# A change to a kernel

A Trainium2 kernel in Tile. Each change is traced through the code before it is run; then its result is given, and at the end why.

## The inputs

From the reference program:

~~~python
D_MODEL = 1024
BATCH = 1
SEQ = 256
DEPTH = 2
DEC_BATCH = 8
DEC_SEQ = 4
PAST_LEN = 2048
PAGE_SIZE = 128
EPS = 1e-6
FFN_DIM = 2816
GLA_HEADS = 4
GLA_DK_TOTAL = D_MODEL // 2
GLA_DV_TOTAL = D_MODEL
GLA_DK = GLA_DK_TOTAL // GLA_HEADS
GLA_DV = GLA_DV_TOTAL // GLA_HEADS
GLA_GATE_RANK = 16
GLA_TAU = 16.0
GLA_CHUNK = 64
SSM_INNER = 2 * D_MODEL
SSM_HEADDIM = 64
SSM_HEADS = SSM_INNER // SSM_HEADDIM
SSM_GROUPS = 4
SSM_DSTATE = 128
SSM_CHUNK = 64
CONV_W = 4
CONV_DIM = SSM_INNER + 2 * SSM_GROUPS * SSM_DSTATE
IN_SPLITS = (GLA_DK_TOTAL, GLA_DK_TOTAL, GLA_DV_TOTAL, GLA_DV_TOTAL, GLA_GATE_RANK,
             SSM_INNER, CONV_DIM, SSM_HEADS, D_MODEL, D_MODEL)
IN_DIM = sum(IN_SPLITS)
kernel_name = "hybrid_gla_ssd_macaron_step"
_drawn_inputs = setup_inputs
def setup_inputs(seed: int = 0) -> dict:
    key = jax.random.key(seed)
    ks = iter(jax.random.split(key, 32))
    def nrm(shape, scale):
        return jax.random.normal(next(ks), shape, jnp.float32) * scale
    def gain(shape):
        return 1.0 + nrm(shape, 0.02)
    Ld = DEPTH
    dt0 = jnp.exp(jax.random.uniform(next(ks), (Ld, SSM_HEADS), jnp.float32,
                                     np.log(1e-3), np.log(1e-1)))
    dt_bias = dt0 + jnp.log(-jnp.expm1(-dt0))
    a_log = jnp.log(jax.random.uniform(next(ks), (Ld, SSM_HEADS), jnp.float32, 1.0, 16.0))
    return {
        "x_prompt": nrm((BATCH, SEQ, D_MODEL), 1.0),
        "x_sample": nrm((DEC_BATCH, DEC_SEQ, D_MODEL), 1.0),
        "state_gla": nrm((Ld, DEC_BATCH, GLA_HEADS, GLA_DK, GLA_DV), 1.0),
        "state_ssm": nrm((Ld, DEC_BATCH, SSM_HEADS, SSM_HEADDIM, SSM_DSTATE), 0.1),
        "state_conv": nrm((Ld, DEC_BATCH, CONV_W - 1, CONV_DIM), 1.0),
        "norm_ffn1": gain((Ld, D_MODEL)),
        "w_ffn1_gu": nrm((Ld, D_MODEL, 2 * FFN_DIM), D_MODEL ** -0.5),
        "w_ffn1_down": nrm((Ld, FFN_DIM, D_MODEL), FFN_DIM ** -0.5),
        "norm_mix": gain((Ld, D_MODEL)),
        "w_in": nrm((Ld, D_MODEL, IN_DIM), D_MODEL ** -0.5),
        "w_gla_a2": nrm((Ld, GLA_GATE_RANK, GLA_DK_TOTAL), GLA_GATE_RANK ** -0.5),
        "b_gla_a2": nrm((Ld, GLA_DK_TOTAL), 0.1),
        "gla_norm": gain((Ld, GLA_DV_TOTAL)),
        "conv_w": nrm((Ld, CONV_W, CONV_DIM), CONV_W ** -0.5),
        "conv_b": nrm((Ld, CONV_DIM), 0.02),
        "dt_bias": dt_bias,
        "a_log": a_log,
        "d_skip": gain((Ld, SSM_HEADS)),
        "ssm_norm": gain((Ld, SSM_INNER)),
        "w_proj_gla": nrm((Ld, GLA_DV_TOTAL, D_MODEL), GLA_DV_TOTAL ** -0.5),
        "w_proj_ssm": nrm((Ld, SSM_INNER, D_MODEL), SSM_INNER ** -0.5),
        "w_out": nrm((Ld, D_MODEL, D_MODEL), D_MODEL ** -0.5),
        "norm_ffn2": gain((Ld, D_MODEL)),
        "w_ffn2_gu": nrm((Ld, D_MODEL, 2 * FFN_DIM), D_MODEL ** -0.5),
        "w_ffn2_down": nrm((Ld, FFN_DIM, D_MODEL), FFN_DIM ** -0.5),
        "norm_final": gain((D_MODEL,)),
    }
def setup_inputs(seed=0):
    import zlib
    import numpy as np
    out = dict(_drawn_inputs(seed))
    spreads = {}
    factors = {'norm_ffn1': 3.518,
     'gla_norm': 23.657,
     'd_skip': 16.33,
     'ssm_norm': 14.269,
     'norm_ffn2': 5.475,
     'norm_final': 7.865}
    for name, (base, spread) in spreads.items():
        noise = np.random.default_rng([zlib.crc32(name.encode()), seed]).standard_normal(out[name].shape)
        drawn = base * np.exp(spread * noise) if base else spread * noise
        out[name] = __import__('jax').numpy.asarray(drawn.astype(out[name].dtype))
    for name, factor in factors.items():
        out[name] = (out[name] * factor).astype(out[name].dtype)
    return out
~~~

## The kernel

This version passes the check below. Parts that the changes do not touch are left out, as marked.

~~~python
from contextlib import ExitStack
import numpy as np
import concourse.bass as bass
import concourse.tile as tile
from concourse import mybir
from concourse._compat import with_exitstack
F32 = mybir.dt.float32
F32R = mybir.dt.float32r
AF = mybir.ActivationFunctionType
ALU = mybir.AluOpType
PSUM = bass.MemoryType.PSUM
DRAM = bass.MemoryType.DRAM
D = 1024
KD = 8
DEPTH = 2
SEQ = 256
NS = 8
DS = 4
NSAMP = NS * DS
NT = SEQ + NSAMP
FFN = 2816
KF = 22
EPS = 1e-6
O_Q, O_K, O_V, O_G, O_ALR, O_Z, O_XBC, O_DT, O_GA, O_GB = (
    0, 512, 1024, 2048, 3072, 3088, 5136, 8208, 8240, 9264)
NB = SEQ + 3 + NS * 7
NCV = NB - 3
T1_BUFS = 4
KM_BUFS = 4
MASK_AHEAD = 3
LAG = 1
SH_DVE = (1,)
GST_BUFS = 12
GLA_AHEAD = 7
SCRATCH = 1024
# ... lines 36 to 38 left out
def _constants():
    p = np.arange(128)[:, None]
    f = np.arange(128)[None, :]
    ident = (p == f)
    tri = (f >= p)
    ones = np.ones((128, 128))
    suf = (p > f)
    mid = np.where(f >= 64, (p >= 64) & (p <= f), 0).astype(float) - np.where(f < 64, (p > f) & (p <= 63), 0)
    mid = np.concatenate([mid, (p <= 63), np.ones((128, 1))], 1) / 16.0
    r = p % 32
    c32 = np.arange(32)[None, :]
    ms = np.concatenate([(r // 4 == c32 // 4) & (c32 >= r), r // 4 == np.arange(8)[None, :]], 1) / 16.0
    tok = lambda a: 8 * (a // 32) + a % 8
    rep = lambda a: a % 32 // 8
    n, c = tok(p), rep(p)
    seq8 = (n // 4 == np.arange(8)[None, :])
    bt = (c == 0) & (n // 4 == c32 // 4) & (c32 >= n)
    btc = (c < 2) & (n // 4 == c32 // 4) & (c32 >= n)
    sel = (c == 2) & (n == c32)
    bt4 = (c == 0) & (n // 4 == tok(f) // 4) & (n <= tok(f))
    bsuf4 = (c == 0) & (n // 4 == tok(f) // 4) & (n > tok(f))
    pk = np.concatenate([c == 0, c == 1, -1.0 * (c >= 2), -1.0 * (c % 2 == 1), -1.0 * (p % 32 == 1)], 1)
    pair = (p // 2 == np.arange(16)[None, :])
    par = (p % 2 == f // 64)
    parc = (p % 2 == rep(f))
    parts = dict(ident=ident, pair=pair, tri=tri, ones=ones, seq8=seq8, btc=btc, sel=sel, pk=pk,
                 par=par, parc=parc, suf=suf, mid=mid, ms=ms, bt=bt, bt4=bt4, bsuf4=bsuf4)
    off, cols = {}, 0
    for k, v in parts.items():
        off[k] = (cols, v.shape[1])
        cols += v.shape[1]
    arr = np.concatenate([np.asarray(v, np.float32) for v in parts.values()], 1)
    return np.ascontiguousarray(arr), off
CONSTS, COFF = _constants()
NKEEP = COFF["par"][0]
def bcast(ap, axis, n):
    a = ap.unsqueeze(axis)
    s = list(a.shape)
    s[axis] = n
    return a.to_broadcast(s)
@with_exitstack
def tile_hybrid_step(
# ... lines 81 to 86 left out
):
    nc = tc.nc
    V, A, G, T = nc.vector, nc.scalar, nc.gpsimd, nc.tensor
    cst = ctx.enter_context(tc.tile_pool(name="cst", bufs=1))
    wpool = ctx.enter_context(tc.tile_pool(name="wpool", bufs=3))
    res = ctx.enter_context(tc.tile_pool(name="res", bufs=1))
    tmp = ctx.enter_context(tc.tile_pool(name="tmp", bufs=1))
    dram = ctx.enter_context(tc.tile_pool(name="dram", bufs=2, space=DRAM))
    ps = ctx.enter_context(tc.tile_pool(name="ps", bufs=1, space=PSUM))
    def psg():
        return ps.tile([128, NT], F32, name="psg", tag="g", bufs=3)
    turn = [0]
    def psf():
        turn[0] = (turn[0] + 1) % 7
        return psg() if turn[0] % 2 else ps.tile([128, 512], F32, name="psg", tag="t", bufs=4)[:, 0:NT]
    def pst(n=512):
        return ps.tile([128, n], F32, name="pst", tag="t", bufs=4)
    def t1(n=NT):
        return tmp.tile([128, NCV], F32, name="t1", tag="t1", bufs=T1_BUFS)[:, 0:n]
    call = cst.tile([128, NKEEP], F32, name="call")
    C = {k: call[:, o:o + n] for k, (o, n) in COFF.items() if o < NKEEP}
    nc.sync.dma_start(out=call[:, 0:128], in_=consts[:, 0:128])
    ident, ones = C["ident"], C["ones"]
    def cz_put(eng, dst, src):
        eng.tensor_copy(out=dst[:, 0:264].rearrange("p (h x) -> p h x", x=132)[:, :, 0:128].rearrange(
            "p h (r c) -> p h r c", c=32)[:, :, :, 16:20], in_=src.rearrange("p (r h t) -> p h r t", h=2, t=4))
    def pack(eng, out, src):
        eng.tensor_copy(out=out.rearrange("p (r c i) -> p r c i", r=4, c=4),
                        in_=bcast(src.rearrange("p (r i) -> p r i", i=8), 2, 4))
    def tr(out, in_, k=128):
        T.transpose(out, in_, ident[0:k, 0:k])
    cz = cst.tile([128, 2, 264], F32, name="cz")
    ones_r = cst.tile([128, 128], F32R, name="ones_r")
    zero = cst.tile([128, 1], F32, name="zero")
    eps = cst.tile([128, 1], F32, name="eps")
# ... lines 122 to 125 left out
    def split(raw, shape):
        h = wpool.tile(shape, F32R, name="wh", tag="wh", bufs=3)
        lo = wpool.tile(shape, F32R, name="wl", tag="wl", bufs=3)
        A.activation(out=h, in_=raw, func=AF.Copy)
        pool_turn[0] += pool_share[0]
        if pool_turn[0] >= 1.0:
            pool_turn[0] -= 1.0
            G.tensor_tensor(out=lo, in0=raw, in1=h, op=ALU.subtract)
        else:
            V.tensor_tensor(out=lo, in0=raw, in1=h, op=ALU.subtract)
        return h, lo
    def weights(src):
        n, c = src.shape[0] // 128, src.shape[1]
        raw = wpool.tile([128, n, c], F32, name="wr", tag="wr", bufs=4)
        nc.sync.dma_start(out=raw, in_=src.rearrange("(k p) c -> p k c", p=128))
        return split(raw, [128, n, c])
    def mm3(out, h, lo, xh, xl, start, stop):
        n = h.shape[1]
        for k in range(n):
            T.matmul(out, lhsT=h[:, k], rhs=xh[k], start=start and k == 0, stop=False)
            T.matmul(out, lhsT=h[:, k], rhs=xl[k], start=False, stop=False)
        for k in range(n):
            T.matmul(out, lhsT=lo[:, k], rhs=xh[k], start=False, stop=stop and k == n - 1)
    def blocks(srcs, x, nblk, first=None, psum=psg, after=1):
        for b in range(nblk):
            out = []
            for src in srcs:
                h, lo = early.pop(0) if early else weights(src[:, b * 128:(b + 1) * 128])
                p = psum()
                mm3(p, h, lo, x[0], x[1], True, True)
                after -= 1
                if first and after == 0:
                    first()
                out.append(p)
            yield b, out
    def norm_w(a):
        t = t1()[0:8, 0:128]
        nc.sync.dma_start(out=t, in_=a.rearrange("(r c) -> r c", c=128))
        p = pst()
        tr(p[:, 0:8], t, 8)
        o = tmp.tile([128, 8], F32, name="n1", tag="n1", bufs=2)
        A.activation(out=o, in_=p[:, 0:8], func=AF.Copy)
        return o
    def params(l, n1):
        pa = t1()[:, 0:128]
        rows = [(norm_mix[l], 16), (norm_ffn2[l], 24), (gla_norm[l], 32),
                (ssm_norm[l], 40), (conv_b[l], 56), (norm_final, 80)]
        ds = tmp.tile([16, 2], F32, name="ds", tag="ds")
# ... lines 174 to 180 left out
        p = pst()
        tr(p[:, 0:88], pa[0:88], 88)
        o = tmp.tile([128, 88], F32, name="prm", tag="prm", bufs=2)
        A.activation(out=o, in_=p[:, 0:88], func=AF.Copy)
        p = pst()
        tr(p[:, 0:96], pb, 96)
        cw = tmp.tile([128, 96], F32, name="cw", tag="cw", bufs=2)
        A.activation(out=cw, in_=p[:, 0:96], func=AF.Copy, scale=0.5)
        V.tensor_scalar(out=o[:, 32:80], in0=o[:, 32:80], scalar1=0.5, scalar2=None, op0=ALU.mult)
        a32 = tmp.tile([32, 2], F32, name="a32", tag="a32", bufs=2)
        nc.sync.dma_start(out=a32[:, 0:1], in_=dt_bias[l].rearrange("(h o) -> h o", o=1))
        nc.sync.dma_start(out=a32[:, 1:2], in_=a_log[l].rearrange("(h o) -> h o", o=1))
        return dict(dsk=o[:, 0:16], n1=n1, nm=o[:, 16:24], n2=o[:, 24:32], gn=o[:, 32:40],
                    sn=o[:, 40:56], cb=o[:, 56:80], nf=o[:, 80:88], cw=cw,
                    dtb=a32[:, 0:1], alog=a32[:, 1:2])
    xt = res.tile([128, KD, NT], F32, name="xt")
    class Norm:
        def __init__(self, w, split=True):
            self.w, self.split = w, split
            self.x = ([], [])
        def add(self, k):
            self.parts(k, xt[:, k])
            self.square(k, xt[:, k], V)
        def parts(self, k, xk):
            if self.split:
                h, lo = xpair()
                wk = self.w[:, k:k + 1]
                A.activation(out=h, in_=xk, func=AF.Copy, scale=wk)
                V.scalar_tensor_tensor(out=lo, in0=xk, scalar=wk, in1=h, op0=ALU.mult, op1=ALU.subtract)
                self.x[0].append(h)
                self.x[1].append(lo)
        def square(self, k, xk, eng):
            if k == 0:
                self.acc = nacc()
                A.activation(out=self.acc, in_=xk, func=AF.Square)
            else:
                t = t1()
                A.activation(out=t, in_=xk, func=AF.Square)
                eng.tensor_tensor(out=self.acc, in0=self.acc, in1=t, op=ALU.add)
        def rms(self):
            p = pst()
            T.matmul(p[:, 0:NT], lhsT=ones, rhs=self.acc, start=True, stop=True)
            return rsqrt_mean(p[:, 0:NT], D)
    def nacc():
        return tmp.tile([128, NT], F32, name="nacc", tag="nacc", bufs=1)
    def xpair():
        return (res.tile([128, NT], F32R, name="xh", tag="xh", bufs=9),
                res.tile([128, NT], F32R, name="xl", tag="xl", bufs=9))
    def rsqrt_mean(p, n):
        r = tmp.tile([128, NT], F32, name="rr", tag="rr", bufs=1)
        A.activation(out=r, in_=p, func=AF.Sqrt, scale=1.0 / n, bias=eps)
        V.reciprocal(out=r, in_=r)
        return r
    def ffn(norm, w_gu, w_dn, nxt, setup=False):
        with tc.tile_pool(name="ffn", bufs=1) as fp:
            hh = fp.tile([128, KF, NT], F32R, name="hh")
            hl = fp.tile([128, KF, NT], F32R, name="hl")
            rh = fp.tile([128, NT], F32, name="rh")
            def first():
                if setup:
                    nc.sync.dma_start(out=call[:, 128:], in_=consts[:, 128:NKEEP])
                norm.r = norm.rms()
            def act(j, pg, pu):
                r = norm.r
                if j == 0:
                    V.tensor_scalar(out=rh, in0=r, scalar1=0.5, scalar2=None, op0=ALU.mult)
                t = t1()
                V.tensor_tensor(out=t, in0=pg, in1=r, op=ALU.mult)
                A.activation(out=t, in_=t, func=AF.Silu)
                h = t1()
                V.tensor_tensor(out=h, in0=t, in1=pu, op=ALU.mult)
                A.activation(out=hh[:, j], in_=h, func=AF.Copy)
                V.tensor_tensor(out=hl[:, j], in0=h, in1=hh[:, j], op=ALU.subtract)
            late = []
            for j, pp in blocks([w_gu[:, 0:FFN], w_gu[:, FFN:2 * FFN]], norm.x, KF, first, psf, 3 if setup else 1):
                late.append((j, *pp))
                if j == 4:
                    nxt = nxt()
                if j or not setup:
                    while late:
                        act(*late.pop(0))
            ks = [(0, 8), (8, 15), (15, 22)]
            for m in range(KD):
                p = psf()
                for ki, (ka, kb) in enumerate(ks):
                    h, lo = weights(w_dn[ka * 128:kb * 128, m * 128:(m + 1) * 128])
                    mm3(p, h, lo, [hh[:, k] for k in range(ka, kb)], [hl[:, k] for k in range(ka, kb)],
                        ki == 0, ki == 2)
                t = t1()
                V.tensor_tensor(out=t, in0=p, in1=rh, op=ALU.mult)
                V.tensor_tensor(out=xt[:, m], in0=xt[:, m], in1=t, op=ALU.add)
                nxt(m)
    def mixer(l, P, norm, nxt):
        W = w_in[l]
        with tc.tile_pool(name="mx", bufs=1) as mx:
            def yblk(dt, n=128):
                return mx.tile([n, NT], dt, name="yb", tag="yb", bufs=17)
            def oblk(dt):
                return mx.tile([128, NT], dt, name="ob", tag="ob", bufs=8)
            yf, yr, ol = [None] * 16, [None] * 16, [None] * 8
            o8 = mx.tile([128, 8, NT], F32, name="o8")
            oh = mx.tile([128, 8, NT], F32R, name="oh")
            X = ([], [])
            def renorm(r):
                for k in range(KD):
                    t = t1()
                    V.scalar_tensor_tensor(out=t, in0=xt[:, k], scalar=norm.w[:, k:k + 1], in1=r,
                                           op0=ALU.mult, op1=ALU.mult)
                    h, lo = xpair()
                    A.activation(out=h, in_=t, func=AF.Copy)
                    V.tensor_tensor(out=lo, in0=t, in1=h, op=ALU.subtract)
                    X[0].append(h)
                    X[1].append(lo)
            dtt = mx.tile([128, 2, 3, 32], F32, name="dtt")
            ac = mx.tile([128, 7, 32], F32, name="ac")
            dec3 = mx.tile([128, 3, 32], F32, name="dec3")
            dtm = mx.tile([128, 3, 32], F32, name="dtm")
            eAs = mx.tile([128, 32], F32, name="eAs")
            decs = mx.tile([128, 128], F32, name="decs")
            mse = mx.tile([128, 16, 32], F32, name="mse")
            acd = dram.tile([32, SEQ], F32, name="acd", tag="acd")
            dA = dtt[:, 1]
            As = ac[:, 6]
            scf = mx.tile([128, 27, 24], F32, name="scf")
            cbufs = [mx.tile([128, NB], F32, name=f"cbuf{i}") for i in range(2)]
            def conv_state():
                for i in range(2):
                    G.memset(cbufs[i][:, 0:3], 0.0)
                rows = state_conv[l].rearrange("s i (a c) -> (s i a) c", c=128)
                for c in range(6):
                    p = pst()
                    t = yblk(F32, 96)[:, 0:128]
                    nc.sync.dma_start(out=t, in_=rows[96 * c:96 * c + 96])
                    tr(p[:, 0:96], t, 96)
                    A.activation(out=scf[:, 4 * c:4 * c + 4], in_=p[:, 0:96].rearrange("p (r a) -> p r a", r=4), func=AF.Copy)
            def dt_chain():
                def s32():
                    return yblk(F32, 32)
                ea = mx.tile([32, 1], F32, name="ea")
# ... lines 320 to 361 left out
                    V.tensor_scalar(out=dtm[:, 2, i:32:2], in0=dtt[:, 0, 2, i:32:2], scalar1=C["pk"][:, i:i + 1],
                                    scalar2=None, op0=ALU.mult)
# ... lines 364 to 378 left out
                asp = mx.tile([128, 16], F32, name="asp")
                V.tensor_scalar(out=asp, in0=As[:, 0:32:2], scalar1=C["pk"][:, 0:1], scalar2=None, op0=ALU.mult)
                V.scalar_tensor_tensor(out=asp, in0=As[:, 1:32:2], scalar=C["pk"][:, 1:2], in1=asp,
                                       op0=ALU.mult, op1=ALU.add)
# ... lines 383 to 394 left out
            def fill_z():
                for j, (pg,) in blocks([W[:, O_Z:O_Z + 2048]], X, 16):
                    yf[j] = yblk(F32)
                    A.activation(out=yf[j], in_=pg, func=AF.Tanh, scale=0.5)
                    V.scalar_tensor_tensor(out=yf[j], in0=yf[j], scalar=1.0, in1=pg, op0=ALU.add, op1=ALU.mult)
                    yield
            def fill_g():
                for j, (pg,) in blocks([W[:, O_G:O_G + 1024]], X, 8):
                    og = oblk(F32)
                    A.activation(out=og, in_=pg, func=AF.Tanh, scale=0.5)
                    V.scalar_tensor_tensor(out=og, in0=og, scalar=1.0, in1=pg, op0=ALU.add, op1=ALU.mult)
                    V.scalar_tensor_tensor(out=o8[:, j], in0=o8[:, j], scalar=P["gn"][:, j:j + 1], in1=og,
                                           op0=ALU.mult, op1=ALU.mult)
                    A.activation(out=oh[:, j], in_=o8[:, j], func=AF.Copy)
                    ol[j] = oblk(F32R)
                    V.tensor_tensor(out=ol[j], in0=o8[:, j], in1=oh[:, j], op=ALU.subtract)
                    yield
            def fill_a():
                def done_a(j, t, pp):
                    V.scalar_tensor_tensor(out=o8[:, j], in0=t, scalar=1.0, in1=pp, op0=ALU.add, op1=ALU.mult)
                yield from gated(W[:, O_GA:O_GA + 1024], X, w_proj_gla[l], [oh[:, k] for k in range(8)], ol, done_a)
            thb = [None] * 8
            def fill_b():
                for j, (pg,) in blocks([W[:, O_GB:O_GB + 1024]], X, 8):
                    thb[j] = oblk(F32)
                    A.activation(out=thb[j], in_=pg, func=AF.Tanh, scale=0.5)
                    yield
            def fillers():
                yield from fill_z()
                yield from fill_g()
                yield from fill_a()
                yield from fill_b()
            F = fillers()
            def run(gen):
                for n in gen:
                    for _ in range(n or 0):
                        next(F, None)
# ... lines 432 to 464 left out
    def gated(wg, X, wp, phs, pls, done):
        for j, (pg,) in blocks([wg], X, 8):
            th = t1()
            A.activation(out=th, in_=pg, func=AF.Tanh, scale=0.5)
            yield
            done(j, th, project(wp, j, phs, pls))
            yield
    def project(wp, j, phs, pls):
        p = psg()
        for k0 in range(0, len(phs), 8):
            h, lo = weights(wp[k0 * 128:(k0 + 8) * 128, j * 128:(j + 1) * 128])
            mm3(p, h, lo, phs[k0:k0 + 8], pls[k0:k0 + 8], k0 == 0, k0 + 8 == len(phs))
        return p
    def gla(l, P, W, norm, X, renorm, dtc, dalt, o8):
        with tc.tile_pool(name="gla", bufs=1) as gp:
            cg = gp.tile([128, CONSTS.shape[1] - NKEEP], F32, name="cg")
            C.update({k: cg[:, o - NKEEP:o - NKEEP + n] for k, (o, n) in COFF.items() if o >= NKEEP})
            qk = gp.tile([128, 8, NT], F32, name="qk")
            q, k = qk[:, 0:4], qk[:, 4:8]
            wa2 = gp.tile([64, 512], F32, name="wa2", tag="k2", bufs=7)
# ... lines 485 to 487 left out
            wa = gp.tile([96, 512], F32R, name="wa", tag="k2", bufs=7)
# ... lines 489 to 491 left out
            raw = wpool.tile([128, KD, 48], F32, name="wr", tag="wr", bufs=4)
# ... lines 493 to 498 left out
            dal = dalt["dal"] = gp.tile([64, NT], F32, name="dal")
# ... lines 500 to 502 left out
            la = [gp.tile([128, 512], F32, name="la", tag="k2", bufs=7) for t in range(3)]
            def la_chain():
                xa = gp.tile([96, NT], F32R, name="xa")
# ... lines 506 to 527 left out
            vt = gp.tile([128, 2, 1024], F32, name="vt")
            vs = gp.tile([128, 1024], F32, name="vs")
            vpk = gp.tile([128, 1024], F32R, name="vpk")
            vps = None
            def vtok(j, t, t4):
                p = pst()
                tr(p[:, 0:128], t[:, 0:128])
                tr(p[:, 128:256], t[:, 128:256])
                tr(p[:, 256:384], t4)
                sl = slice(j * 128, (j + 1) * 128)
                A.activation(out=vt[:, :, sl], in_=p[:, 0:256].rearrange("p (a b) -> p a b", a=2), func=AF.Copy)
                V.tensor_scalar(out=vs[:, sl], in0=p[:, 256:384], scalar1=C["pk"][:, 0:1], scalar2=None, op0=ALU.mult)
                A.activation(out=vpk[:, sl], in_=p[:, 256:384], func=AF.Copy)
                V.scalar_tensor_tensor(out=vpk[:, sl], in0=vpk[:, sl], scalar=C["pk"][:, 3:4], in1=p[:, 256:384],
                                       op0=ALU.mult, op1=ALU.add)
            last = None
            for j, (pg,) in blocks([W[:, O_V:O_V + 1024]], norm.x, 8):
                t = t1()
                V.tensor_tensor(out=t, in0=pg, in1=r, op=ALU.mult)
                t4 = gp.tile([128, 128], F32, name="t4", tag="t4", bufs=2)
# ... lines 548 to 555 left out
            scal = gp.tile([128, 2, 4, 3], F32, name="scal")
# ... lines 557 to 559 left out
            for t in range(2):
                ts = slice(t * 128, (t + 1) * 128)
                for hp in range(2):
# ... lines 563 to 567 left out
                    eq = gp.tile([128, 2, 130], F32, name="eq", tag="eq", bufs=2)
                    ek = gp.tile([128, 2, 128], F32, name="ek", tag="ek", bufs=2)
# ... lines 570 to 582 left out
                s = gp.tile([128, 4, 128], F32, name="sc", tag="k2", bufs=7)
                G.memset(s[64:128, :, 0:64], 0.0)
                V.tensor_tensor(out=s[0:64], in0=p4[0:64], in1=bcast(C["tri"][0:64], 1, 4), op=ALU.mult)
# ... lines 586 to 591 left out
                kt = gp.tile([128, 512], F32, name="ktok", tag="k2", bufs=7)
# ... lines 593 to 600 left out
            es = gp.tile([128, 4, 40], F32, name="es")
            en = gp.tile([128, 4, 32], F32, name="en")
# ... lines 603 to 609 left out
            k4 = gp.tile([128, 512], F32, name="k4", tag="k2", bufs=7)
# ... lines 611 to 614 left out
            scs = gp.tile([128, 4, 32], F32, name="scs")
            V.tensor_tensor(out=scs, in0=p4, in1=bcast(C["bt"], 1, 4), op=ALU.mult)
            G.tensor_tensor(out=scs, in0=scs, in1=bcast(C["sel"], 1, 4), op=ALU.add)
            yield 1
            ko = gp.tile([128, 512], F32, name="ko", tag="k2", bufs=7)
# ... lines 620 to 627 left out
            kpk = gp.tile([128, 512], F32R, name="kpk", tag="k2", bufs=7)
            A.activation(out=kpk, in_=p, func=AF.Copy)
            V.scalar_tensor_tensor(out=kpk, in0=kpk, scalar=C["pk"][:, 2:3], in1=p, op0=ALU.mult, op1=ALU.add)
            yield 1
            def gst(name):
                return gp.tile([128, 2, 256], F32, name=name, tag="gst", bufs=GST_BUFS)
# ... lines 634 to 662 left out
            def load(i):
                hp, s = items[i]
                sts[i] = gst("gst")
                nc.sync.dma_start(out=sts[i], in_=state_gla[l, s, 2 * hp:2 * hp + 2].rearrange("h k v -> k h v"))
            def mask(i):
                hp, s = items[i]
                km = gp.tile([128, 256], F32R, name="km", tag="km", bufs=KM_BUFS)
                A.activation(out=km, in_=kpk[:, 256 * hp:256 * hp + 256], func=AF.Copy, scale=C["seq8"][:, s:s + 1])
                kms[i] = km
            def reads(i):
                hp, h = items[i]
                if h == 0:
                    for hh in range(2):
                        cz_put(V, cz[:, hh], q[:, 2 * hp + hh, sp])
                    yo[hp] = ps.tile([128, 2, 256], F32, name="gyo", tag="acc", bufs=1)
                for hh in range(2):
                    for r in range(4):
                        T.matmul(yo[hp][32 * r:32 * r + 32, hh], lhsT=cz[:, hh, 128 * h + 32 * r:128 * h + 32 * r + 32],
                                 rhs=sts[i + r][:, hh], start=h == 0 and hh == 0, stop=h == 1 and hh == 1)
# ... lines 682 to 694 left out
            def outputs(hp):
                vp = vs[:, 512 * hp:512 * hp + 512]
                V.tensor_tensor(out=vp, in0=vp, in1=yo[hp].rearrange("p h v -> p (h v)"), op=ALU.add)
                yield 1
                p = pst()
                p4 = p[:, 0:128].rearrange("p (b t) -> p b t", b=4)
                for b in range(4):
                    hb = 4 * hp + b
                    T.matmul(p4[:, b], lhsT=vs[:, hb * 128:(hb + 1) * 128], rhs=scs[:, hb // 2], start=b == 0, stop=b == 3)
                V.tensor_copy(out=o8[:, 4 * hp:4 * hp + 4, sp], in_=p4)
# ... lines 705 to 729 left out
            rp = gp.tile([128, NT], F32R, name="rp")
            A.activation(out=rp, in_=ro, func=AF.Copy)
            V.scalar_tensor_tensor(out=rp, in0=rp, scalar=C["pk"][:, 4:5], in1=ro, op0=ALU.mult, op1=ALU.add)
# ... lines 733 to 738 left out
    def ssd(l, P, W, X, yf, dtm, ac, dec3, eAs, decs, mse, acd, ysq, scf, cbufs, yr, yblk, proj):
# ... lines 740 to 742 left out
        with tc.tile_pool(name="ssd", bufs=1) as sp_:
            def conv(pg, cb, tag, bufs):
# ... lines 745 to 749 left out
                acc = sp_.tile([128, NCV], F32, name="cacc", tag="cacc", bufs=1)
# ... lines 751 to 756 left out
                o = sp_.tile([128, NT], F32, name=tag, tag=tag, bufs=bufs)
# ... lines 758 to 764 left out
            def bass_sample(a):
                v = a[:, SEQ + 3 - 3:NCV]
                return v.rearrange("p (s t) -> p s t", t=7)[:, :, 3:7]
            def conv_last(cb, buf):
                G.tensor_copy(out=scf[:, 24:27, cb], in_=buf[:, SEQ:SEQ + 3])
                sb = buf[:, SEQ + 3:NB].rearrange("p (s t) -> p s t", t=7)
                G.tensor_copy(out=scf[:, 0:24, cb].rearrange("p (s t) -> p s t", t=3), in_=sb[:, :, 4:7])
            def conv_store(c):
                n, dst = (96, conv_s[l]) if c < 6 else (72, conv_p[l])
                p = pst()
                tr(p[0:n, 0:128], scf[:, 4 * c:4 * c + n // 24].rearrange("p r a -> p (r a)"))
                o = sp_.tile([96, 128], F32, name="cno", tag="h2", bufs=H2_BUFS)
                A.activation(out=o[0:n], in_=p[0:n, 0:128], func=AF.Copy)
                nc.sync.dma_start(out=dst.rearrange("s i (a c) -> (s i a) c", c=128)[96 * c % 576:96 * c % 576 + n], in_=o[0:n])
            R = {}
            yh = sp_.tile([128, 16, NT], F32R, name="yh")
            xs_blocks = blocks([W[:, O_XBC:O_XBC + 2048]], X, 16)
            def stage_bc(g):
                bc = []
                for cb in (16 + g, 20 + g):
                    for _, (pg,) in blocks([W[:, O_XBC + cb * 128:O_XBC + cb * 128 + 128]], X, 1):
                        o, buf = conv(pg, cb, "bcf", 2)
                    bc.append(o)
                    conv_last(cb, buf)
                R["bc", g] = bc
            def stage_pack(g):
                Bf, Cf = R.pop(("bc", g))
                czv = cz[:, g % 2]
                cz_put(G, czv, Cf[:, sp])
                b4 = sp_.tile([128, 128], F32, name="b4", tag="b4", bufs=3)
                pack(G, b4, Bf[:, sp])
                R["gp", g] = Bf, Cf, czv, b4
            def stage_group(g):
                Bf, Cf, czv, b4 = R.pop(("gp", g))
                p = pst()
                tr(p[:, 0:128], Bf[:, 0:128])
                tr(p[:, 128:256], Bf[:, 128:256])
                tr(p[:, 256:384], b4)
                bt = sp_.tile([128, 2, 128], F32, name="bt", tag="bt", bufs=2)
                A.activation(out=bt, in_=p[:, 0:256].rearrange("p (a b) -> p a b", a=2), func=AF.Copy)
                bpk = sp_.tile([128, 128], F32R, name="bpk", tag="bpk", bufs=2)
                A.activation(out=bpk, in_=p[:, 256:384], func=AF.Copy)
                V.scalar_tensor_tensor(out=bpk, in0=bpk, scalar=C["pk"][:, 3:4], in1=p[:, 256:384], op0=ALU.mult, op1=ALU.add)
                p = pst()
                T.matmul(p[:, 0:256], lhsT=Bf[:, 0:128], rhs=Cf[:, 0:256], start=True, stop=True)
                T.matmul(p[:, 256:384], lhsT=Bf[:, 128:256], rhs=Cf[:, 128:256], start=True, stop=True)
                T.matmul(p[:, 384:416], lhsT=b4, rhs=Cf[:, sp], start=True, stop=True)
                cb3 = sp_.tile([128, 3, 128], F32, name="cb3", tag="cb3", bufs=2)
                p3 = p[:, 0:384].rearrange("p (a t) -> p a t", a=3)
                V.tensor_tensor(out=cb3[:, 0:3:2], in0=p3[:, 0:3:2], in1=bcast(C["tri"], 1, 2), op=ALU.mult)
                A.activation(out=cb3[:, 1], in_=p3[:, 1], func=AF.Copy)
                cbs = sp_.tile([128, 32], F32, name="cbs", tag="cbs", bufs=2)
                V.tensor_tensor(out=cbs, in0=p[:, 384:416], in1=C["btc"], op=ALU.mult)
                G.tensor_tensor(out=cbs, in0=cbs, in1=C["sel"], op=ALU.add)
                ms = sp_.tile([128, 4, 32], F32, name="msm", tag="msm", bufs=2)
                G.tensor_tensor(out=ms, in0=mse[:, 4 * g:4 * g + 4], in1=bcast(cbs, 1, 4), op=ALU.mult)
                R["g", g] = czv, bt, bpk, cb3, ms
            def stage_mask(g):
                bpk = R["g", g][2]
                bm = sp_.tile([128, NS, 128], F32R, name="bm", tag="bm", bufs=1)
                for s in range(NS):
                    A.activation(out=bm[:, 4 * (s % 2) + s // 2], in_=bpk, func=AF.Copy, scale=C["seq8"][:, s:s + 1])
                R["bm", g] = bm
            def state_view(t, j, hf):
                return t[l, hf:NS:2, 2 * j:2 * j + 2].rearrange("s h p d -> (h p) s d")
            def stage_load(j):
                R["st", j] = [sp_.tile([128, 4, 128], F32, name="st", tag="st", bufs=8) for _ in range(2)]
                for hf in range(2):
                    nc.sync.dma_start(out=R["st", j][hf], in_=state_view(state_ssm, j, hf))
            def stage_h(hg, i):
                p = pst()
                for a in range(4):
                    st = R["st", 2 * hg + a % 2][i // 2]
                    tr(p[:, a * 128:(a + 1) * 128], st[:, 2 * (i % 2) + a // 2])
                sh = sp_.tile([128, 512], F32, name="sh", tag="h2", bufs=H2_BUFS)
                if i in SH_DVE:
                    V.tensor_copy(out=sh, in_=p)
                else:
                    A.activation(out=sh, in_=p, func=AF.Copy)
                R["sh", hg, i] = sh
            def stage_h2(hg, i):
                if i < 3:
                    return
                yo = ps.tile([128, 256], F32, name="yo", tag="acc", bufs=1)
                czv = R["g", hg // 2][0]
                for h in range(2):
                    for r in range(4):
                        T.matmul(yo[32 * r:32 * r + 32], lhsT=czv[:, 128 * h + 32 * r:128 * h + 32 * r + 32],
                                 rhs=R["sh", hg, 2 * h + r // 2][:, 256 * (r % 2):256 * (r % 2) + 256],
                                 start=h == 0, stop=h == 1)
                if i == 3:
                    yos = sp_.tile([128, 4, 64], F32, name="yos", tag="h1", bufs=3)
                    V.tensor_tensor(out=yos, in0=yo.rearrange("p (h q) -> p h q", h=4),
                                    in1=bcast(eAs[:, 4 * hg:4 * hg + 4], 2, 64), op=ALU.mult)
                    R["yos", hg] = yos
            def stage_x(j):
                _, (pg,) = next(xs_blocks)
                xs, buf = conv(pg, j, "xs", 3)
                conv_last(j, buf)
                x4 = sp_.tile([128, 128], F32, name="b4", tag="b4", bufs=3)
                pack(G, x4, xs[:, sp])
                acb = sp_.tile([128, 2, SEQ], F32, name="acb", tag="acb", bufs=2)
                nc.sync.dma_start(out=acb, in_=acd[2 * j:2 * j + 2].partition_broadcast(128))
                R["x", j] = xs, x4, acb
            def stage_m(j):
                xs, x4, acb = R.pop(("x", j))
                cb3 = R["g", j // 4][3]
                p = pst()
                tr(p[:, 0:128], xs[:, 0:128])
                tr(p[:, 128:256], xs[:, 128:256])
                tr(p[:, 256:384], x4)
                m = sp_.tile([128, 2, 3, 128], F32, name="m", tag="m", bufs=2)
                for hh in range(2):
                    hd = 2 * j + hh
                    ab = acb[:, hh]
                    A.activation(out=m[:, hh, 0], in_=ab[:, 0:128], func=AF.Relu, scale=-1.0, bias=A0[:, hd:hd + 1])
                    A.activation(out=m[:, hh, 1], in_=ab[:, 128:256], func=AF.Exp, bias=F0[:, hd:hd + 1])
                    A.activation(out=m[:, hh, 2], in_=ab[:, 128:256], func=AF.Relu, scale=-1.0, bias=A1[:, hd:hd + 1])
                m02 = m[:, :, 0:3:2]
                A.activation(out=m02, in_=m02, func=AF.Exp, scale=-1.0)
                xg = sp_.tile([128, 3, 128], F32, name="xg", tag="xg", bufs=2)
                xd = sp_.tile([128, 3, 128], F32, name="xd", tag="xd", bufs=2)
                h2 = slice(2 * j, 2 * j + 2)
                V.tensor_tensor(out=xg.rearrange("p t (h q) -> p t h q", h=2),
                                in0=p[:, 0:384].rearrange("p (t h q) -> p t h q", t=3, h=2),
# ... lines 890 to 894 left out
                xpk = sp_.tile([128, 128], F32R, name="xpk", tag="xpk", bufs=2)
                A.activation(out=xpk, in_=xd[:, 2], func=AF.Copy)
                V.scalar_tensor_tensor(out=xpk, in0=xpk, scalar=C["pk"][:, 2:3], in1=xd[:, 2], op0=ALU.mult, op1=ALU.add)
                R["m", j] = xs, m, xg, xd, xpk
            def stage_y(j):
                xs, m, xg, xd, xpk = R.pop(("m", j))
                czv, bt, bpk, cb3, ms = R["g", j // 4]
                bm, yos, sts = R["bm", j // 4], R["yos", j // 2], R["st", j]
                y = pst()
                for hf in range(2):
                    for r in range(4):
                        n = 8 * j + 2 * r + hf
                        G.tensor_scalar(out=sts[hf][:, r], in0=sts[hf][:, r], scalar1=decs[:, n:n + 1], scalar2=None,
                                        op0=ALU.mult)
                yo2 = yos[:, 2 * (j % 2):2 * (j % 2) + 2].rearrange("p h q -> p (h q)")
                V.tensor_tensor(out=yo2, in0=yo2, in1=xg[:, 2], op=ALU.add)
                for hh in range(2):
                    rows = slice(64 * hh, 64 * hh + 64)
                    T.matmul(y[rows, 0:256], lhsT=xg[:, 0, rows], rhs=m[:, hh, 0:2].rearrange("p a t -> p (a t)"),
                             start=True, stop=False)
                    T.matmul(y[rows, 128:256], lhsT=xg[:, 1, rows], rhs=m[:, hh, 2], start=False, stop=True)
                T.matmul(y[:, sp], lhsT=yo2, rhs=ms[:, j % 4], start=True, stop=True)
                pS = y[:, 384:512]
                T.matmul(pS, lhsT=xd[:, 0], rhs=bt[:, 0], start=True, stop=False)
                T.matmul(pS, lhsT=xd[:, 1], rhs=bt[:, 1], start=False, stop=True)
                t = t1()
                V.scalar_tensor_tensor(out=t, in0=xs, scalar=P["dsk"][:, j:j + 1], in1=y[:, 0:NT],
                                       op0=ALU.mult, op1=ALU.add)
                if j % 2 == 0:
                    R["so", j // 2] = sp_.tile([128, 2, 128], F32, name="so", tag="h1", bufs=3)
                so = R["so", j // 2]
                A.activation(out=so[:, j % 2], in_=pS, func=AF.Copy)
                G.tensor_tensor(out=yf[j], in0=t, in1=yf[j], op=ALU.mult)
                sn = P["sn"][:, j:j + 1]
                A.activation(out=yh[:, j], in_=yf[j], func=AF.Copy, scale=sn)
                yr[j] = yblk(F32R)
                V.scalar_tensor_tensor(out=yr[j], in0=yf[j], scalar=sn, in1=yh[:, j], op0=ALU.mult, op1=ALU.subtract)
                t = t1()
                A.activation(out=t, in_=yf[j], func=AF.Square, scale=0.5)
                G.tensor_tensor(out=ysq, in0=ysq, in1=t, op=ALU.add)
                for hf in range(2):
                    p = pst()
                    T.matmul(p, lhsT=xpk, rhs=bm[:, 4 * hf:4 * hf + 4].rearrange("p s d -> p (s d)"),
                             start=True, stop=True)
                    V.tensor_tensor(out=sts[hf].rearrange("p s d -> p (s d)"), in0=sts[hf].rearrange("p s d -> p (s d)"),
                                    in1=p, op=ALU.add)
                    nc.sync.dma_start(out=state_view(ssm_s, j, hf), in_=sts[hf])
                if j % 2:
                    hg = j // 2
                    nc.sync.dma_start(out=ssm_p[l, 0, 4 * hg:4 * hg + 4].rearrange("h p d -> (h p) d").rearrange(
                        "(j q) d -> q j d", q=128), in_=so)
            stage_bc(0)
# ... lines 947 to 953 left out
            stage_x(1)
            stage_mask(0)
            stage_h(0, 0)
            yield 1
# ... lines 958 to 961 left out
            stage_h2(0, 1)
            yield 1
            stage_h(0, 3)
            for j in range(16):
                g, hg = j // 4, j // 2
                odd, nx = j % 2, hg < 7
                if j + 3 < 16:
                    stage_load(j + 3)
                if odd and nx:
                    stage_h(hg + 1, 1)
                if j + 2 < 16:
                    stage_x(j + 2)
                if not odd:
                    stage_h2(hg, 2)
                    stage_h2(hg, 3)
                elif nx:
                    stage_h2(hg + 1, 0)
                if j == 0:
                    stage_bc(1)
# ... lines 981 to 984 left out
                if nx:
                    stage_h(hg + 1, 2 if odd else 0)
                    if odd:
                        stage_h2(hg + 1, 1)
                if j == 1 or j in (4, 8):
                    stage_group(g + 1)
                stage_y(j)
                if odd and nx:
                    stage_h(hg + 1, 3)
                if j % 4 == 3 and g < 3:
                    stage_mask(g + 1)
                    if g < 2:
                        stage_bc(g + 2)
                        stage_pack(g + 2)
                yield (2 if j % 4 == 3 else 1)
            proj(yh, conv_store)
    with tc.tile_pool(name="init", bufs=1) as ip:
        xi = ip.tile([128, 3, D], F32, name="xi")
        for i in range(4):
            cs = slice(256 * i, 256 * i + 256)
            nc.sync.dma_start(out=xi[:, 0:2, cs], in_=x_prompt[0, :, cs].rearrange("(t p) c -> p t c", p=128))
            if i == 0:
                nc.sync.dma_start(out=xi[0:32, 2], in_=x_sample.rearrange("s t d -> (s t) d"))
                n1 = norm_w(norm_ffn1[0])
        N = Norm(n1)
        pool_share[0] = 1.0
        for k in range(KD):
            p = psf()
            ks = slice(k * 128, (k + 1) * 128)
            for t, n in enumerate((128, 128, 32)):
                tr(p[:, t * 128:t * 128 + n], xi[0:n, t, ks], n)
            N.parts(k, p)
            V.tensor_copy(out=xt[:, k], in_=p)
            if k in (PRE0, PRE1):
# ... lines 1019 to 1024 left out
    PP = [None] * (DEPTH + 1)
    PP[0] = n1
    for l in range(DEPTH):
        def prep1():
            if l == 0:
                A.activation(out=ones_r, in_=ones, func=AF.Copy)
            PP[l] = params(l, PP[l])
            norms[1] = Norm(PP[l]["nm"])
            return norms[1].add
        def prep2():
            if l + 1 < DEPTH:
                PP[l + 1] = norm_w(norm_ffn1[l + 1])
                norms[0] = Norm(PP[l + 1])
                return norms[0].add
            norms[0] = Norm(None, split=False)
            late = []
            def tok(m, u):
                p = pst()
                for t, n in enumerate((128, 128, 32)):
                    tr(p[0:n, t * 128:(t + 1) * 128], u[:, t * 128:t * 128 + n])
                ms = slice(m * 128, (m + 1) * 128)
                A.activation(out=yo[:, 0:2, ms], in_=p[:, 0:256].rearrange("p (t c) -> p t c", t=2), func=AF.Copy)
                A.activation(out=yo[0:32, 2, ms], in_=p[0:32, 256:384], func=AF.Copy)
            def last(m):
                if late:
                    tok(*late.pop())
                norms[0].add(m)
                u = t1()
                V.tensor_scalar(out=u, in0=xt[:, m], scalar1=PP[l]["nf"][:, m:m + 1], scalar2=None, op0=ALU.mult)
                late.append((m, u))
                if m == KD - 2:
                    A.activation(out=rt[:, 0:1], in_=norms[0].acc[:, 0:1], func=AF.Sqrt)
                if m == KD - 1:
                    tok(*late.pop())
# ... lines 1059 to 1063 left out
        with tc.tile_pool(name="fin", bufs=1) as op:
            if l == DEPTH - 1:
                yo = op.tile([128, 3, D], F32, name="yo")
                rt = op.tile([128, 3], F32, name="rt")
                G.memset(rt, 1.0)
            ffn(N3, w_ffn2_gu[l], w_ffn2_down[l], prep2)
            N = norms[0]
# ... lines 1071 to 1087 left out
_INS = ["x_prompt", "x_sample", "state_gla", "state_ssm", "state_conv",
# ... lines 1089 to 1091 left out
_OUTS = [(1, 256, 1024), (8, 4, 1024), (2, 1, 4, 128, 256), (2, 1, 32, 64, 128), (2, 1, 3, 3072),
         (2, 8, 4, 128, 256), (2, 8, 32, 64, 128), (2, 8, 3, 3072)]
def kernel(**inputs):
# ... lines 1095 to 1098 left out
    for name in _INS + ["consts"]:
        a = np.ascontiguousarray(CONSTS if name == "consts" else inputs[name])
        arrays[f"in_{name}_dram"] = a
        args.append(nc.dram_tensor(f"in_{name}_dram", a.shape, mybir.dt.from_np(a.dtype), kind="ExternalInput").ap())
    for i, shape in enumerate(_OUTS):
        args.append(nc.dram_tensor(f"out_{i}_dram", shape, F32, kind="ExternalOutput").ap())
# ... lines 1105 to 1109 left out
~~~

## The check

Each version is built for the chip and then run in the instruction-level simulator with its race detector on. The run must end, and the outputs must be finite and agree with the reference within bounds. A version can fail by a data race, a semaphore race, a deadlock, NaN or inf, wrong values, a read of memory that it has not written, or a refusal by the build. The simulator fills memory that was never written with NaN and refuses most reads of bytes that still belong to an earlier tile. Tile gives a tile its slot at its first write; tiles of one tag take their slots in the order in which the code first writes them, while other ready work may be reordered; a deadlock over slots is found when the kernel is built.

## Change 1, to the kernel above

~~~diff
--- before.py
+++ after.py
@@ -52,6 +52,7 @@
     rep = lambda a: a % 32 // 8
     n, c = tok(p), rep(p)
     seq8 = (n // 4 == np.arange(8)[None, :])
+    seq2 = (n // 4 % 2 == np.arange(2)[None, :])
     bt = (c == 0) & (n // 4 == c32 // 4) & (c32 >= n)
     btc = (c < 2) & (n // 4 == c32 // 4) & (c32 >= n)
     sel = (c == 2) & (n == c32)
@@ -61,7 +62,7 @@
     pair = (p // 2 == np.arange(16)[None, :])
     par = (p % 2 == f // 64)
     parc = (p % 2 == rep(f))
-    parts = dict(ident=ident, pair=pair, tri=tri, ones=ones, seq8=seq8, btc=btc, sel=sel, pk=pk,
+    parts = dict(ident=ident, pair=pair, tri=tri, ones=ones, seq8=seq8, seq2=seq2, btc=btc, sel=sel, pk=pk,
                  par=par, parc=parc, suf=suf, mid=mid, ms=ms, bt=bt, bt4=bt4, bsuf4=bsuf4)
     off, cols = {}, 0
     for k, v in parts.items():
@@ -821,12 +822,12 @@
                 R["g", g] = czv, bt, bpk, cb3, ms
             def stage_mask(g):
                 bpk = R["g", g][2]
-                bm = sp_.tile([128, NS, 128], F32R, name="bm", tag="bm", bufs=1)
-                for s in range(NS):
-                    A.activation(out=bm[:, 4 * (s % 2) + s // 2], in_=bpk, func=AF.Copy, scale=C["seq8"][:, s:s + 1])
+                bm = sp_.tile([128, 2, 128], F32R, name="bm", tag="bm", bufs=2)
+                for s in range(2):
+                    A.activation(out=bm[:, s], in_=bpk, func=AF.Copy, scale=C["seq2"][:, s:s + 1])
                 R["bm", g] = bm
             def state_view(t, j, hf):
-                return t[l, hf:NS:2, 2 * j:2 * j + 2].rearrange("s h p d -> (h p) s d")
+                return t[l, 4 * hf:4 * hf + 4, 2 * j:2 * j + 2].rearrange("s h p d -> (h p) s d")
             def stage_load(j):
                 R["st", j] = [sp_.tile([128, 4, 128], F32, name="st", tag="st", bufs=8) for _ in range(2)]
                 for hf in range(2):
@@ -834,8 +835,8 @@
             def stage_h(hg, i):
                 p = pst()
                 for a in range(4):
-                    st = R["st", 2 * hg + a % 2][i // 2]
-                    tr(p[:, a * 128:(a + 1) * 128], st[:, 2 * (i % 2) + a // 2])
+                    st = R["st", 2 * hg + a % 2][i % 2]
+                    tr(p[:, a * 128:(a + 1) * 128], st[:, 2 * (a // 2) + i // 2])
                 sh = sp_.tile([128, 512], F32, name="sh", tag="h2", bufs=H2_BUFS)
                 if i in SH_DVE:
                     V.tensor_copy(out=sh, in_=p)
@@ -903,7 +904,7 @@
                 y = pst()
                 for hf in range(2):
                     for r in range(4):
-                        n = 8 * j + 2 * r + hf
+                        n = 8 * j + 4 * hf + r
                         G.tensor_scalar(out=sts[hf][:, r], in0=sts[hf][:, r], scalar1=decs[:, n:n + 1], scalar2=None,
                                         op0=ALU.mult)
                 yo2 = yos[:, 2 * (j % 2):2 * (j % 2) + 2].rearrange("p h q -> p (h q)")
@@ -932,10 +933,13 @@
                 t = t1()
                 A.activation(out=t, in_=yf[j], func=AF.Square, scale=0.5)
                 G.tensor_tensor(out=ysq, in0=ysq, in1=t, op=ALU.add)
+                pu = [pst(), pst()]
+                for r in (0, 2, 1, 3):
+                    rows = slice(32 * r, 32 * r + 32)
+                    T.matmul(pu[r // 2][:, 256 * (r % 2):256 * (r % 2) + 256], lhsT=xpk[rows],
+                             rhs=bm[rows].rearrange("p s d -> p (s d)"), start=True, stop=True)
                 for hf in range(2):
-                    p = pst()
-                    T.matmul(p, lhsT=xpk, rhs=bm[:, 4 * hf:4 * hf + 4].rearrange("p s d -> p (s d)"),
-                             start=True, stop=True)
+                    p = pu[hf]
                     V.tensor_tensor(out=sts[hf].rearrange("p s d -> p (s d)"), in0=sts[hf].rearrange("p s d -> p (s d)"),
                                     in1=p, op=ALU.add)
                     nc.sync.dma_start(out=state_view(ssm_s, j, hf), in_=sts[hf])
@@ -988,11 +992,11 @@
                         stage_h2(hg + 1, 1)
                 if j == 1 or j in (4, 8):
                     stage_group(g + 1)
+                    stage_mask(g + 1)
                 stage_y(j)
                 if odd and nx:
                     stage_h(hg + 1, 3)
                 if j % 4 == 3 and g < 3:
-                    stage_mask(g + 1)
                     if g < 2:
                         stage_bc(g + 2)
                         stage_pack(g + 2)
~~~

### Trace

1. The diff in order.
- Constants: `seq2`, two columns, enters `parts` before `par`, so later offsets and `NKEEP` grow by 2.
- `stage_mask`: `bm` goes from [128, 8, 128] with one buffer to [128, 2, 128] with two, scaled by `seq2`.
- `state_view`: half `hf` now holds sequences 4hf to 4hf+3 instead of those of parity hf.
- `stage_h`: picks `[i % 2]` and inner index `2 * (a // 2) + i // 2`.
- `stage_y`, decay: `n = 8 * j + 4 * hf + r`.
- `stage_y`, update: two `pst()` tiles `pu`, four matmuls on 32 partitions each, in the order r = 0, 2, 1, 3.
- Main loop: `stage_mask(g + 1)` moves from j = 3, 7, 11 to follow `stage_group(g + 1)` at j = 1, 4, 8.

2. Who writes `C["seq2"]`? It lies below `COFF["par"][0]`, so it is inside `call`. The DMAs `call[:, 0:128]` and `call[:, 128:]` from `consts[:, 128:NKEEP]` cover it; both are sized by `NKEEP`. `ident` still occupies columns 0 to 127. `cg` takes its offsets relative to `NKEEP`, so its size and relative layout are unchanged. `call` grows 8 bytes per partition, while `bm` falls from 4096 to 2 x 1024 = 2048 bytes. No space question arises.

3. Does the two-column mask select the right tokens? `pack` puts token 8r+i at column 32r+8c+i, and the transpose makes that the partition. Partition block r therefore holds tokens 8r to 8r+7, which are sequences 2r and 2r+1. In that block `n // 4 % 2` is `i // 4`, so `bm[:, 0]` keeps sequence 2r and `bm[:, 1]` keeps 2r+1. Summing over block r alone drops only partitions that the old `seq8` mask made zero. The replicas c of the high/low packing stay inside the block. The arithmetic is preserved.

4. Do the products land beside the right states? r = 0 goes to `pu[0][:, 0:256]` for sequences 0 and 1; r = 1 to `pu[0][:, 256:512]` for 2 and 3; r = 2 to `pu[1][:, 0:256]` for 4 and 5; r = 3 to `pu[1][:, 256:512]` for 6 and 7. `sts[hf]` has inner index s meaning sequence 4hf+s. They agree. Load and store both use the same `state_view`, and its slice still has four sequences.

5. Does the decay index still match? Formerly inner r of half hf was sequence 2r+hf with n = 8j+2r+hf. Now it is sequence 4hf+r with n = 8j+4hf+r. Both are 8j plus the sequence number: j = 0 covers 0 to 7, j = 15 covers 120 to 127, within the 128 columns of `decs`.

6. Does `stage_h2` still read the right transposes? It takes `R["sh", hg, 2 * h + r // 2]` at column 256(r%2). Old: i//2 = h, i%2 = r//2, a//2 = r%2, giving sequence 2(2(r//2)+r%2)+h = 2r+h. New: 4(r//2)+2(r%2)+h, which is also 2r+h. For r = 3, h = 1 both give 7. Each `stage_h` now touches one half of each of two j blocks, and `stage_load` fills both halves together. At j = 0, `stage_h(1, 0)` needs blocks 2 and 3, and `stage_load(3)` precedes it in that trip. The indices close.

7. Could the earlier masks overwrite a live `bm` or lack a `bpk`? Mask 1 at j = 1 takes the second slot while mask 0 serves j = 0 to 3. Mask 2 at j = 4 takes mask 0's slot, whose last readers are in `stage_y(3)`. Mask 3 at j = 8 takes mask 1's slot, last read in `stage_y(7)`. `stage_group(g + 1)` stores `R["g", g + 1]` on the line before each of these. For mask 0, the `stage_group(0)` call is in left-out lines, but `stage_mask(0)` keeps its place. No slot cycle appears.

8. Can the PSUM tag `t` run out in `stage_y`? `y`, `pu[0]` and `pu[1]` are at most three of four slots, and the readers of `y` (`t`, `so`) are written earlier in the code. First writes are r = 0 for `pu[0]`, then r = 2 for `pu[1]`, matching code order. Each `pu` tile is 512 fp32, exactly one bank. No deadlock follows.

9. Are the new operands legal? `xpk[rows]` and `bm[rows]` are both F32R, start at the same partition 0, 32, 64 or 96, and output 128 partitions x 256 columns. The Trainium skill's TensorE page allows row positions at those four starts. K = 32, N = 256. Each matmul has `start=True, stop=True`; r = 1 clears the written-bits of r = 0 but not its data, and r = 0 never accumulates again. Flags do no harm.

10. What orders r = 0 against r = 1? Both write the bank of `pu[0]` on all four partition quadrants: r = 0 from row tile (0, 0), r = 1 from row tile (32, 0). Formerly a full 128-row matmul filled the bank alone. The skill's TensorE page says matmuls on distinct row groups run concurrently, starting about 4 ns apart, while 256 columns take about 107 ns even warm. With r = 2 between them, r = 1 may start some 8 ns after r = 0. The order 0, 2, 1, 3 therefore separates issue, not execution.

11. Does a dependency close it? The two writes are on one engine and touch disjoint columns of one tile. Two TensorE instructions in a bank get queue order only, and that order is insufficient across row tiles of one tiling mode; separate PSUM tiles per row tile would make it safe. Here two row tiles share each `pu`. A wait of r = 2 for a free slot concerns earlier readers of `pu[1]`, not completion of r = 0, and the reader `V.tensor_tensor` comes after all four. The skill's PSUM page states that two TensorE writes from different row tiles of one tiling mode into one bank and quadrant raise a collision, with wrong sums or an error. The same pair recurs as r = 2 and r = 3 in `pu[1]`.

12. Do existing matmuls already do this? The printed ones with fewer rows (`tr` with k = 8, 32, 96) start at partition 0, and the tiled ones, `yo[32 * r:...]` and `y[rows, ...]`, are column tiles with all 128 rows. They do not establish safety for row tiles. The left-out `update` cannot be judged.

13. Weighing: indices, masks, slots, flags and space all close, so finite wrong values from layout, an unwritten read or a slot deadlock are not expected. The open fault is the bank shared by r = 0 and r = 1, and by r = 2 and r = 3, unordered across row tiles, met first at `stage_y(0)`. The remaining doubt is whether the detector treats the interleaved pair as overlapping. The forecast is a data race through a PSUM bank conflict.

Verdict before the run: it fails with a data race (chance of passing: 36 in 100).

### Result

The version failed with a data race.

~~~text
PsumBankConflict: PSUM bank conflict (core 0): PE WRITE(pst_4936) and the earlier PE WRITE(pst_4936) both use PSUM bank 1, partitions 0-31, and nothing orders them: the earlier instruction is PE instruction #2880 and engine PE is only synchronized with PE instructions through #2844. PSUM collision: two Tensor Engine matmuls from different row tiles (stationary operands at SBUF partitions 0 and 32, tiling mode 32x128) write the same PSUM bank quadrant (partitions 0-127 and 0-127) without ordering. The PE array runs different row tiles of one tiling mode concurrently; on trn2 this is NRT error 1004 (PSUM_COLLISION) at 4 or more fp32 columns per matmul and silently wrong sums at 1-2 columns.
Prior Instruction I-4938 :  PE Matmult out=[dt.float32@pst_4936_set:[[512, 128], [1, 256]]] in=[dt.float32r@bm_4560_set:[[256, 32], [1, 256]], dt.float32r@xpk_4628_set:[[128, 32], [1, 128]]] start_tensor_calc=True stop_tensor_calc=True tile_size=(32, 128) tile_position=(0, 0) 
Current Instruction I-4940 :  PE Matmult out=[dt.float32@pst_4936_set+256:[[512, 128], [1, 256]]] in=[dt.float32r@bm_4560_set+8192:[[256, 32], [1, 256]], dt.float32r@xpk_4628_set+4096:[[128, 32], [1, 128]]] start_tensor_calc=True stop_tensor_calc=True tile_size=(32, 128) tile_position=(32, 0)  update:S[PE_49]+=3
~~~

## Trying a fix

Steps 10 and 11 found it: `pst_4936` is `pu[0]`, the earlier write (I-4938) is r = 0 at tile position (0, 0), and the current write (I-4940) is r = 1 at (32, 0), offset 256. Each row tile needs its own PSUM tile; `pu[1]` needs the same for r = 2 and 3.

~~~diff
--- before.py
+++ after.py
@@ -934,14 +934,13 @@
                 A.activation(out=t, in_=yf[j], func=AF.Square, scale=0.5)
                 G.tensor_tensor(out=ysq, in0=ysq, in1=t, op=ALU.add)
-                pu = [pst(), pst()]
-                for r in (0, 2, 1, 3):
+                for r in range(4):
                     rows = slice(32 * r, 32 * r + 32)
-                    T.matmul(pu[r // 2][:, 256 * (r % 2):256 * (r % 2) + 256], lhsT=xpk[rows],
-                             rhs=bm[rows].rearrange("p s d -> p (s d)"), start=True, stop=True)
-                for hf in range(2):
-                    p = pu[hf]
-                    V.tensor_tensor(out=sts[hf].rearrange("p s d -> p (s d)"), in0=sts[hf].rearrange("p s d -> p (s d)"),
-                                    in1=p, op=ALU.add)
-                    nc.sync.dma_start(out=state_view(ssm_s, j, hf), in_=sts[hf])
+                    p = pst()[:, 0:256]
+                    T.matmul(p, lhsT=xpk[rows], rhs=bm[rows].rearrange("p s d -> p (s d)"), start=True, stop=True)
+                    hf = r // 2
+                    st = sts[hf][:, 2 * (r % 2):2 * (r % 2) + 2].rearrange("p s d -> p (s d)")
+                    V.tensor_tensor(out=st, in0=st, in1=p, op=ALU.add)
+                    if r % 2:
+                        nc.sync.dma_start(out=state_view(ssm_s, j, hf), in_=sts[hf])
                 if j % 2:
                     hg = j // 2
~~~

Each row tile now writes its own bank, and a bank is reused only after the `V.tensor_tensor` that read it. Five tiles of tag `t` pass through four slots per `stage_y`, but every reader is written before the next request, so no slot cycle appears. Each add covers sequences 2r and 2r+1 of `sts[hf]`, and the store follows both adds. The remaining risk is a later fault that the first message hid; passing is likely. Chance of passing: 90 in 100.

The patched version passed the check.

The run confirms that one PSUM tile per 32-row matmul removes the conflict for all four row blocks; the patched version was not run on a chip. The patch cures the fault and keeps the two-column mask, the earlier `stage_mask` and the 32-row matmuls. It gives up the order r = 0, 2, 1, 3 and the two shared tiles: four adds of 256 columns replace two of 512. The two stores remain. The printed lines show no other place to mend.

## Why change 1 failed

The deciding rule stands in the message and in the Trainium skill's PSUM page: different row tiles of one tiling mode may not write one bank and quadrant without ordering. Before the change, each update matmul used all 128 rows and filled a bank alone, so no row tiles met there. A chip would be harmed too: the skill's measurements give error 1004 at 4 or more columns, and each matmul here writes 256.

The trace in hindsight. The forecast was right. Steps 10 and 11 decided it.

Step 12 is false in its list: "`tr` with k = 8, 32, 96" omits the printed `tr(p[:, 0:88], pa[0:88], 88)`. The printed short sizes are 8, 32, 88 and 96, and the conclusion stands.

The result settles step 13's doubt whether the detector flags the pair. The same fault named for r = 2 and r = 3 in `pu[1]` was not reported; the patched version lacks it, since each row tile has its own PSUM tile. That the reported pair is from `stage_y(0)` is likely; the message names no j.

Step 2's "both are sized by `NKEEP`" holds for `call[:, 128:]` and its source `consts[:, 128:NKEEP]`, not for the first DMA, which is fixed at 128 columns; the coverage it concludes stands.

Step 7 leaned on a left-out `stage_group(0)` call, and step 6 on a left-out load of block 2.

To carry over. When a full-row matmul is split into matmuls whose stationary operands start at SBUF partitions 0, 32, 64 and 96, check that no two of these row tiles write the same PSUM bank and quadrant unordered. Disjoint columns, or another matmul issued between them, do not make it safe.
